# A change to a kernel

A Trainium2 kernel in Tile for eight cores. Each change is traced through the code before it is run; then its result is given, and at the end why.

## The inputs

From the reference program:

~~~python
D_MODEL = 1024
BATCH = 1
SEQ = 2048
DEPTH = 1
CHUNK = 64
Q_BLOCK = 128
EPS = 1e-6
D_MIX = D_MODEL
M_HEADS = 4
M_WIDTH = D_MIX // 2
M_HEAD_DIM = M_WIDTH // M_HEADS
CONV_WIDTH = 4
A_HEADS = 4
A_WIDTH = D_MIX - M_WIDTH
A_HEAD_DIM = A_WIDTH // A_HEADS
A_QK_DIM = A_HEAD_DIM // 2
IN_SIZES = (2 * M_WIDTH, M_WIDTH, M_WIDTH, M_HEADS, M_HEADS, A_WIDTH, A_WIDTH, A_WIDTH)
IN_COLS = sum(IN_SIZES)
IN_SPLITS = tuple(int(s) for s in np.cumsum(IN_SIZES)[:-1])
N_GROUPS = 4
EXPERTS_PER_GROUP = 8
N_EXPERTS = N_GROUPS * EXPERTS_PER_GROUP
TOP_K = 2
D_EXPERT = D_MODEL // 2
MOE_BLOCK = 256
kernel_name = 'hymba_mlstm_diffattn_hmoe_block'
_drawn_inputs = setup_float32
def setup_float32(seed: int = 0) -> dict:
    key = jax.random.key(0)
    ks = jax.random.split(key, 24)
    nrm = jax.random.normal
    f32 = jnp.float32
    L = DEPTH
    gain = lambda k, n: 1.0 + 0.01 * nrm(k, (L, n), f32)
    return {
        'x': nrm(ks[0], (BATCH, SEQ, D_MODEL), f32),
        'norm1_w': gain(ks[1], D_MODEL),
        'w_in': nrm(ks[2], (L, D_MODEL, IN_COLS), f32) * D_MODEL ** -0.5,
        'b_igate': 0.1 * nrm(ks[3], (L, M_HEADS), f32),
        'b_fgate': jnp.linspace(3.0, 6.0, M_HEADS, dtype=f32)[None, :] + 0.1 * nrm(ks[4], (L, M_HEADS), f32),
        'conv_w': nrm(ks[5], (L, CONV_WIDTH, 2 * M_WIDTH), f32) * CONV_WIDTH ** -0.5,
        'conv_b': 0.01 * nrm(ks[6], (L, 2 * M_WIDTH), f32),
        'm_norm_w': gain(ks[7], M_HEAD_DIM),
        'q_norm_w': gain(ks[8], A_QK_DIM),
        'k_norm_w': gain(ks[9], A_QK_DIM),
        'lambda_q1': 0.1 * nrm(ks[10], (L, A_QK_DIM), f32),
        'lambda_k1': 0.1 * nrm(ks[11], (L, A_QK_DIM), f32),
        'lambda_q2': 0.1 * nrm(ks[12], (L, A_QK_DIM), f32),
        'lambda_k2': 0.1 * nrm(ks[13], (L, A_QK_DIM), f32),
        'a_norm_w': gain(ks[14], A_HEAD_DIM),
        'w_out': nrm(ks[15], (L, D_MIX, D_MODEL), f32) * D_MIX ** -0.5,
        'norm2_w': gain(ks[16], D_MODEL),
        'w_group': nrm(ks[17], (L, D_MODEL, N_GROUPS), f32) * D_MODEL ** -0.5,
        'b_group': 0.01 * nrm(ks[18], (L, N_GROUPS), f32),
        'w_expert': nrm(ks[19], (L, D_MODEL, N_EXPERTS), f32) * D_MODEL ** -0.5,
        'b_expert': 0.01 * nrm(ks[20], (L, N_EXPERTS), f32),
        'w_gate': nrm(ks[21], (L, N_EXPERTS, D_MODEL, D_EXPERT), f32) * D_MODEL ** -0.5,
        'w_up': nrm(ks[22], (L, N_EXPERTS, D_MODEL, D_EXPERT), f32) * D_MODEL ** -0.5,
        'w_down': nrm(ks[23], (L, N_EXPERTS, D_EXPERT, D_MODEL), f32) * D_EXPERT ** -0.5,
    }
def setup_float32(seed=0):
    import zlib
    import numpy as np
    out = dict(_drawn_inputs(seed))
    spreads = {}
    factors = {'b_igate': 64.0,
     'conv_b': 4.506,
     'm_norm_w': 3.869,
     'q_norm_w': 5.106,
     'k_norm_w': 4.231,
     'lambda_q1': 5.857,
     'a_norm_w': 4.498,
     'norm2_w': 3.208,
     'b_group': 5.835,
     'b_expert': 4.807}
    for name, (base, spread) in spreads.items():
        noise = np.random.default_rng([zlib.crc32(name.encode()), seed]).standard_normal(out[name].shape)
        drawn = base * np.exp(spread * noise) if base else spread * noise
        out[name] = __import__('jax').numpy.asarray(drawn.astype(out[name].dtype))
    for name, factor in factors.items():
        out[name] = (out[name] * factor).astype(out[name].dtype)
    return out
def setup_inputs():
    return {k: jnp.asarray(v).astype(jnp.bfloat16) for k, v in setup_float32(0).items()}
~~~

## The kernel

This version passes the check below. Parts that the changes do not touch are left out, as marked.

~~~python
import math
from contextlib import ExitStack
import concourse.bass as bass
from concourse import mybir
A = mybir.AluOpType
AF = mybir.ActivationFunctionType
AX = mybir.AxisListType
F32 = mybir.dt.float32
BF = mybir.dt.bfloat16
F16 = mybir.dt.float16
I32 = mybir.dt.int32
U32 = mybir.dt.uint32
GROUPS = [list(range(8))]
DBG = False
EPS = 1e-6
CAP = 128
XC = 64
NEG = -30000.0
def input_shard_spec():
    return {}
def kernel(tc, ins, outs):
    nc = tc.nc
    V, S, G, T = nc.vector, nc.scalar, nc.gpsimd, nc.tensor
# ... lines 24 to 27 left out
    def dump(name, ap, shape, dt=F32):
        if DBG:
            d = nc.dram_tensor("dbg_" + name, list(shape), dt, kind="Internal")
            dma(out=d[tuple(slice(None) for _ in shape)], in_=ap)
    xall = [nc.dram_tensor(f"xall{a}", [1024, 1024], BF, kind="Internal") for a in range(2)]
    pc = [nc.dram_tensor(f"pc{a}", [1024, 1024], BF, kind="Internal") for a in range(2)]
    es = ExitStack()
    with es:
        per = es.enter_context(tc.sbuf_pool(name="per", bufs=1))
        ps = es.enter_context(tc.psum_pool(name="ps", bufs=2))
        sm = es.enter_context(tc.sbuf_pool(name="sm", bufs=2))
        def pst(tag, shape, dt=F32):
            return ps.tile(shape, dt, name="ps_" + tag, tag=tag)
        identf = per.tile([128, 128], F32, name="identf")
        G.memset(identf[:], 0.0)
        G.affine_select(out=identf[:], in_=identf[:], compare_op=A.not_equal, fill=1.0, base=0, pattern=[[-1, 128]], channel_multiplier=1)
        identb = per.tile([128, 128], BF, name="identb")
        V.tensor_copy(identb[:], identf[:])
        identh = per.tile([128, 128], F16, name="identh")
        V.tensor_copy(identh[:], identf[:])
        onesf = per.tile([128, 128], F32, name="onesf")
        V.memset(onesf[:], 1.0)
        onesh = per.tile([128, 128], F16, name="onesh")
        V.memset(onesh[:], 1.0)
        us = per.tile([128, 128], F32, name="us")
        G.affine_select(out=us[:], in_=onesf[:], compare_op=A.is_gt, fill=0.0, base=0, pattern=[[1, 128]], channel_multiplier=-1)
        cmask = per.tile([128, 4, 128], BF, name="cmask")
        G.memset(cmask[:], 0.0)
        G.affine_select(out=cmask[:], in_=cmask[:], compare_op=A.is_ge, fill=NEG, base=0, pattern=[[0, 4], [1, 128]], channel_multiplier=-1)
        mrow = per.tile([1, 2, 128], F16, name="mrow")
# ... lines 58 to 60 left out
        mhalf = per.tile([128, 16], F32, name="mhalf")
        V.memset(mhalf[:], -0.5)
        iota8 = per.tile([128, 8], F32, name="iota8")
        G.iota(iota8[:], pattern=[[1, 8]], base=0, channel_multiplier=0, allow_small_or_imprecise_dtypes=True)
        zer16 = per.tile([128, 128], F32, name="zer16")
        V.memset(zer16[:], 0.0)
        pidf = per.tile([128, 1], F32, name="pidf")
        V.tensor_copy(pidf[:], iota8[:, bass.ds(pid, 1)])
        i88 = per.tile([128, 4], F32, name="i88")
        V.tensor_scalar(out=i88[:], in0=iota8[:, 0:4], scalar1=8.0, scalar2=None, op0=A.mult)
        pg4 = per.tile([128, 4], F32, name="pg4")
        V.tensor_scalar(out=pg4[:], in0=i88[:], scalar1=pidf[:], scalar2=None, op0=A.add)
        usm1 = per.tile([128, 128], F16, name="usm1")
        V.tensor_scalar(out=usm1[:], in0=us[:], scalar1=-1.0, scalar2=None, op0=A.add)
        def rsqrt_into(outt, x, scale, eps, n):
            t = sm.tile([128, 16], F32, name="rst", tag="rst")
            V.tensor_scalar(out=t[:, 0:n], in0=x, scalar1=scale, scalar2=eps, op0=A.mult, op1=A.add)
            G.tensor_tensor(out=outt, in0=t[:, 0:n], in1=mhalf[:, 0:n], op=A.pow)
        def run(*gens):
            for g in gens:
                for _ in g:
                    pass
        def step(g, n=1):
            for _ in range(n):
                next(g, None)
        ENG = {mybir.EngineType.PE, mybir.EngineType.DVE, mybir.EngineType.Activation, mybir.EngineType.Pool}
# ... lines 87 to 91 left out
        oh16 = pB.tile([16, 16, 128], F16, name="oh16")
# ... lines 93 to 95 left out
        def load_x(i):
            t = pb2.tile([128, 1024], BF, name="xin", tag="xin", bufs=6)
            dma(out=t[:], in_=x[i * 128:(i + 1) * 128, :])
            xts.append(t)
        load_x(0)
        vr = per.tile([28, 128], BF, name="vr")
        dma(out=vr[0:8, :], in_=ins["norm1_w"][0].rearrange("(k p) -> k p", p=128))
        wv = ins["w_in"][0].rearrange("(k p) n -> p k n", p=128)
        wA = pP.tile([128, 8, 386], BF, name="wA")
        wG = pP.tile([128, 8, 8], BF, name="wG")
        wB = pP.tile([128, 8, 256], BF, name="wB")
# ... lines 107 to 116 left out
        bqk = pP.tile([128, 2, 64], BF, name="bqk")
# ... lines 118 to 128 left out
        bgt = per.tile([128, 2, 4], BF, name="bgt")
        dma(out=bgt[:, 0, :], in_=ins["b_igate"][0].partition_broadcast(128))
        dma(out=bgt[:, 1, :], in_=ins["b_fgate"][0].partition_broadcast(128))
        lamv = pP.tile([128, 4, 64], BF, name="lamv")
        for k, nme in enumerate(["lambda_q1", "lambda_k1", "lambda_q2", "lambda_k2"]):
            dma(out=lamv[:, k, :], in_=ins[nme][0].partition_broadcast(128))
        brb = per.tile([128, 36], BF, name="brb")
        dma(out=brb[:, 0:4], in_=ins["b_group"][0].partition_broadcast(128))
        dma(out=brb[:, 4:36], in_=ins["b_expert"][0].partition_broadcast(128))
        w2b = per.tile([128, 1024], BF, name="w2b")
        dma(out=w2b[:], in_=ins["norm2_w"][0].partition_broadcast(128))
        wrb = per.tile([128, 8, 36], BF, name="wrb")
        dma(out=wrb[:, :, 0:4], in_=ins["w_group"][0].rearrange("(k p) n -> p k n", p=128))
        dma(out=wrb[:, :, 4:36], in_=ins["w_expert"][0].rearrange("(k p) n -> p k n", p=128))
        xo = per.tile([128, 2, 1024], BF, name="xo")
        for a in range(2):
            dma(out=xo[:, a, :], in_=x[bass.ds(pid * 128 + a * 1024, 128), :])
        eg, eu, ed = {}, {}, {}
        def load_expert(pool, g, which="gu", gate=False):
            for nme, key, dct in (("g", "w_gate", eg), ("u", "w_up", eu)):
                if nme in which:
                    t = pool.tile([128, 8, 512], BF, name=f"e{nme}{g}")
                    if gate:
                        G.tensor_copy(t[0:1, 0, 0:1], rcv[1][0:1, 0, 0:1])
                    dma(out=t[:], in_=ins[key][0][bass.ds(pid + 8 * g, 1)].rearrange("e (k p) f -> p (e k) f", p=128))
                    dct[g] = t
        def load_down(pool, g):
            td = pool.tile([128, 4, 1024], BF, name=f"ed{g}")
            dma(out=td[:], in_=ins["w_down"][0][bass.ds(pid + 8 * g, 1)].rearrange("e (k p) f -> p (e k) f", p=128))
            ed[g] = td
        x1 = [per.tile([128, 1024], F32, name=f"x1{a}") for a in range(2)]
        zt = x1[0][:, 0:512].bitcast(BF)
        V.memset(x1[0][:, 0:512], 0.0)
        vc = per.tile([128, 28], F32, name="vc")
# ... lines 163 to 165 left out
        w1s = per.tile([128, 8], F32, name="w1s")
        V.tensor_scalar(out=w1s[:], in0=vc[:, 0:8], scalar1=32.0, scalar2=None, op0=A.mult)
        cw = per.tile([128, 10], F32, name="cw")
        wan = per.tile([128, 1], F32, name="wan")
        wqk = pP.tile([128, 64], F32, name="wqk")
        lp = pP.tile([128, 2, 64], F32, name="lp")
        lsum = per.tile([128, 2], F32, name="lsum")
        lexp = per.tile([128, 2], F32, name="lexp")
        neglam = per.tile([128, 1], F32, name="neglam")
        gb = per.tile([128, 2], F32, name="gb")
        brt = per.tile([128, 36], F32, name="brt")
        wr = per.tile([128, 8, 36], F32, name="wr")
# ... lines 178 to 193 left out
        oh8 = pP.tile([8, 4, 128], F16, name="oh8")
        oh8s = pP.tile([8, 4], F32, name="oh8s")
        V.tensor_reduce(out=oh8s[:], in_=identf[0:8, 0:8].rearrange("p (j h) -> p j h", h=2), axis=AX.X, op=A.add)
        V.tensor_copy(oh8[:], oh8s[:].unsqueeze(2).to_broadcast([8, 4, 128]))
        ss = pB.tile([128, 16], F32, name="ss")
        rs = pB.tile([128, 16], F32, name="rs")
        vx = pB.tile([128, 16, 129], F16, name="vx")
        mm = pB.tile([128, 16, 2, 65], F16, name="mm")
        gt = pB.tile([128, 16, 2], F32, name="gt")
        pre = [pP.tile([128, 3 + 2048], F16, name=f"pre{s}") for s in range(2)]
        qkT = [pB.tile([128, 2048], F16, name=f"qkT{s}") for s in range(2)]
        xT, QK, KB, QB, SD, rbs, qks, t4s = [], [], [], [], [], {}, {}, {}
        whi = pP.tile([128, 8, 386], F16, name="whi")
        wlo = pP.tile([128, 8, 130], F16, name="wlo")
        wB16 = pP.tile([128, 8, 256], F16, name="wB16")
        def stage_x(g):
            xTg = pb2.tile([128, 8, 512], BF, name="xT", tag="xT")
            xT.append(xTg)
            for j in range(4):
# ... lines 213 to 217 left out
                junk = pb2.tile([128, 1024], BF, name="junk", tag="junk")
                S.activation(out=junk[:], in_=xts[i][:], func=AF.Square, accum_out=ss[:, i:i + 1])
            t4 = pb2.tile([128, 4], F32, name="t4", tag="t4", bufs=3)
# ... lines 221 to 223 left out
            rhl = pb2.tile([128, 4, 2], F16, name="rhl", tag="rhl")
# ... lines 225 to 227 left out
        def stage_proj(g):
            xTg = xT[g]
            qk = pb2.tile([128, 4, 130], F32, name="qk", tag="qk")
# ... lines 231 to 245 left out
        def stage_qk(g):
            qk = qks[g]
            qv = qk[:, :, 0:128].rearrange("p j (c f) -> p j c f", c=2)
            sq = pb2.tile([128, 4, 2, 64], F32, name="sq", tag="sq", bufs=1)
            S.activation(out=sq[:], in_=qv, func=AF.Square)
            s8 = pb2.tile([128, 8], F32, name="s8", tag="s8")
            V.tensor_reduce(out=s8[:], in_=sq[:].rearrange("p j c f -> p (j c) f"), axis=AX.X, op=A.add)
            e4 = pb2.tile([128, 4], F32, name="e4", tag="e4")
            V.tensor_scalar(out=e4[:], in0=t4s[g][:], scalar1=64 * EPS, scalar2=None, op0=A.mult)
            V.tensor_tensor(out=s8[:].rearrange("p (j c) -> p j c", c=2), in0=s8[:].rearrange("p (j c) -> p j c", c=2), in1=e4[:].unsqueeze(2).to_broadcast([128, 4, 2]), op=A.add)
            rn = pb2.tile([128, 8], F32, name="rn", tag="rn")
            G.tensor_tensor(out=rn[:], in0=s8[:], in1=mhalf[:, 0:8], op=A.pow)
            rnv = rn[:].rearrange("p (j c) -> p j c", c=2)
            qn = pb2.tile([128, 4, 2, 64], F32, name="qn", tag="qn")
            V.tensor_tensor(out=qn[:], in0=qv, in1=rnv.unsqueeze(3).to_broadcast([128, 4, 2, 64]), op=A.mult)
            qw = pb2.tile([128, 4, 64], F32, name="qw", tag="qw")
            G.tensor_tensor(out=qw[:], in0=qn[:, :, 0, :], in1=wqk[:].unsqueeze(1).to_broadcast([128, 4, 64]), op=A.mult)
            SA = pb2.tile([128, 4, 2, 64], F16, name="SA", tag="SA")
            SB = pb2.tile([128, 4, 2, 64], F16, name="SB", tag="SB")
            SC = pb2.tile([128, 4, 65], F16, name="SC", tag="SC")
            SDg = pB.tile([128, 4, 65], F16, name=f"SD{g}")
# ... lines 267 to 273 left out
            QKg = pB.tile([128, 2, 512], F16, name=f"QK{g}")
            KBg = pB.tile([65, 512], F16, name=f"KB{g}")
# ... lines 276 to 286 left out
        def stage_mqk(g):
# ... lines 288 to 290 left out
            rrow = pb2.tile([8, 128], F16, name="rrow", tag="rrow")
# ... lines 292 to 295 left out
            rb = pb2.tile([128, 512], F32, name="rb", tag="rb")
            S.copy(rb[:], prb[:].rearrange("p a b -> p (a b)"))
            for s in range(2):
# ... lines 299 to 304 left out
                y = pb2.tile([128, 512], F32, name="y", tag="y")
# ... lines 306 to 308 left out
                th = pb2.tile([128, 512], F32, name="th", tag="th")
                S.activation(out=th[:], in_=y[:], func=AF.Tanh)
                V.scalar_tensor_tensor(out=qkT[s][:, o:o + 512], in0=th[:], scalar=1.0, in1=y[:], op0=A.add, op1=A.mult)
        snd = [per.tile([128, 8, 192], F16, name=f"snd{a}") for a in range(2)]
        rcv = [per.tile([128, 8, 192], F16, name="rcv")] * 2
        QBs = {}
        def attn_max(g, tag="mm"):
            nmx = pB.tile([128, 4, 4], F32, name="nmx", tag="nmx", bufs=2)
# ... lines 317 to 329 left out
            QBg = pB.tile([65, 512], F16, name="QB", tag="QB", bufs=3)
# ... lines 331 to 333 left out
        def attn(g, lo=0, hi=99):
# ... lines 335 to 341 left out
            def scores(kt):
                kg, kj = divmod(kt, 4)
                q0 = kj * 128 if kg == g else 0
                w = 512 - q0
                pS = pst("s", [128, 512])
                sc[kt] = (pS, q0, w)
                T.matmul(pS[:, 0:w], lhsT=QK[kg][:, 1, kj * 128:(kj + 1) * 128], rhs=QK[g][:, 0, q0:512], start=True, stop=False)
                T.matmul(pS[:, 0:w], lhsT=KB[kg][:, kj * 128:(kj + 1) * 128], rhs=QBg[:, q0:512], start=False, stop=True)
            for kt in range(lo, min(lo + 2, last)):
                scores(kt)
            for kt in range(lo, last):
                kg = kt // 4
                pS, q0, w = sc[kt]
                pT = pB.tile([128, 512], F16, name="pT", tag="pT", bufs=3)
# ... lines 356 to 365 left out
            rl = pB.tile([128, 4], F32, name="rl", tag="rl", bufs=2)
# ... lines 367 to 397 left out
        gif = pB.tile([128, 2, 16], F32, name="gif")
        for k in range(2):
            V.tensor_scalar(out=gif[:, k, :], in0=gt[:, :, k], scalar1=gb[:, k:k + 1], scalar2=None, op0=A.add)
        fab = pB.tile([128, 16], F32, name="fab")
        V.scalar_tensor_tensor(out=fab[:], in0=gif[:, 1, :], scalar=-1.0, in1=gif[:, 1, :], op0=A.mult, op1=A.min)
        fe = pB.tile([128, 16], F32, name="fe")
        S.activation(out=fe[:], in_=fab[:], func=AF.Exp)
        fl = pB.tile([128, 16], F32, name="fl")
        S.activation(out=fl[:], in_=fe[:], func=AF.Ln, bias=1.0)
        V.scalar_tensor_tensor(out=gif[:, 1, :], in0=gif[:, 1, :], scalar=0.0, in1=fl[:], op0=A.min, op1=A.subtract)
# ... lines 408 to 410 left out
        gr = pB.tile([16, 2, 128], F32, name="gr")
        V.tensor_copy(gr[:], pg[:])
        R3 = pB.tile([16, 3, 128], F32, name="R3")
        bi = pB.tile([16, 128], F32, name="bi")
        V.tensor_tensor_scan(out=bi[:], data0=gr[:, 1, :], data1=zer16[0:16, :], initial=0.0, op0=A.add, op1=A.add)
        po1 = pst("tp", [16, 1])
        T.matmul(po1[:], lhsT=us[0:16, 0:16], rhs=bi[:, 127:128], start=True, stop=True)
        off = pB.tile([16, 1], F32, name="off")
        V.tensor_copy(off[:], po1[:])
        V.tensor_scalar(out=R3[:, 2, :], in0=bi[:], scalar1=off[:], scalar2=None, op0=A.add)
        V.tensor_tensor(out=R3[:, 0, :], in0=gr[:, 0, :], in1=R3[:, 2, :], op=A.subtract)
        cm = pB.tile([16, 128], F32, name="cm")
        V.tensor_tensor_scan(out=cm[:], data0=R3[:, 0, :], data1=R3[:, 0, :], initial=0.0, op0=A.max, op1=A.max)
        po2 = pst("tp", [1, 16])
        T.matmul(po2[:], lhsT=cm[:, 127:128], rhs=identf[0:16, 0:16], start=True, stop=True)
        mrw = pB.tile([1, 17], F32, name="mrw")
        V.memset(mrw[:, 0:1], 0.0)
        trow = pB.tile([1, 16], F32, name="trow")
        V.tensor_copy(trow[:], po2[:])
        V.tensor_tensor_scan(out=mrw[:, 1:17], data0=trow[:], data1=trow[:], initial=0.0, op0=A.max, op1=A.max)
        po3 = pst("tp", [16, 1])
        T.matmul(po3[:], lhsT=mrw[:, 0:16], rhs=onesf[0:1, 0:1], start=True, stop=True)
        mpc = pB.tile([16, 1], F32, name="mpc")
        V.tensor_copy(mpc[:], po3[:])
        V.tensor_scalar(out=R3[:, 1, :], in0=cm[:], scalar1=mpc[:], scalar2=None, op0=A.max)
        nml = pB.tile([16, 2, 128], F16, name="nml")
        V.tensor_scalar(out=nml[:, 0, :], in0=R3[:, 1, :], scalar1=-1.0, scalar2=None, op0=A.mult)
        V.scalar_tensor_tensor(out=nml[:, 1, :], in0=R3[:, 1, :], scalar=-1.0, in1=nml[:, 0, :], op0=A.mult, op1=A.subtract)
        pbc = pst("tp", [128, 17])
        T.matmul(pbc[:], lhsT=onesf[0:1, :], rhs=mrw[:], start=True, stop=True)
        mbc = pB.tile([128, 17], F32, name="mbc")
# ... lines 442 to 445 left out
        tok = pB.tile([128, 3, 16], F32, name="tok")
        V.tensor_copy(tok[:], pt3[:])
        LSC = -0.5 * math.log(128.0)
        ab = pB.tile([128, 16], F32, name="ab")
        V.tensor_scalar(out=ab[:], in0=tok[:, 0, :], scalar1=LSC, scalar2=None, op0=A.add)
        ge = pB.tile([128, 4, 16], F32, name="ge")
        V.tensor_tensor(out=ge[:, 0, :], in0=tok[:, 0, :], in1=mbc[:, 1:17], op=A.subtract)
        V.scalar_tensor_tensor(out=ge[:, 1, :], in0=mbc[:, 0:16], scalar=LSC, in1=tok[:, 1, :], op0=A.add, op1=A.subtract)
        V.tensor_tensor(out=ge[:, 2, :], in0=mbc[:, 0:16], in1=mbc[:, 1:17], op=A.subtract)
        V.scalar_tensor_tensor(out=ge[:, 3, :], in0=tok[:, 2, :], scalar=-1.0, in1=tok[:, 1, :], op0=A.mult, op1=A.subtract)
        V.tensor_scalar(out=ge[:, 3, :], in0=ge[:, 3, :], scalar1=85.0, scalar2=None, op0=A.min)
        gx = pB.tile([128, 4, 16], F32, name="gx")
# ... lines 458 to 474 left out
        pd2 = es.enter_context(tc.sbuf_pool(name="pd2", bufs=2))
        esC = ExitStack()
        pC = esC.enter_context(tc.sbuf_pool(name="pC", bufs=2))
        wo = pC.tile([128, 8, 1024], BF, name="wo", bufs=1)
# ... lines 479 to 481 left out
        def mlstm(g):
# ... lines 483 to 486 left out
            ktok = pb2.tile([128, 4, 128], F16, name="ktok", tag="ktok")
            S.copy(ktok[:], pk[:])
            wvt = pb2.tile([128, 4, 65], F16, name="wvt", tag="wvt")
# ... lines 490 to 493 left out
            for j in range(4):
                i = 4 * g + j
                C = pb2.tile([128, 65], F32, name="C", tag="C")
# ... lines 497 to 500 left out
                Ch = pb2.tile([128, 65], F16, name="Ch", tag="Ch", bufs=6)
# ... lines 502 to 508 left out
            D = pb2.tile([128, 4, 128], F32, name="D", tag="D", bufs=1)
# ... lines 510 to 515 left out
            Pm = pb2.tile([128, 4, 128], F16, name="Pm", tag="Pm")
# ... lines 517 to 520 left out
            nt = pb2.tile([128, 4, 65], F32, name="nt", tag="nt", bufs=1)
# ... lines 522 to 528 left out
            ni = pb2.tile([128, 4, 65], F32, name="ni", tag="ni", bufs=1)
# ... lines 530 to 532 left out
            dn = pb2.tile([128, 4], F32, name="dn", tag="dn")
# ... lines 534 to 536 left out
            rc = pb2.tile([128, 4], F32, name="rc", tag="rc")
            V.reciprocal(rc[:], dn[:])
            tg_ = pb2.tile([128, 4, 64], F32, name="tg", tag="tg", bufs=1)
            S.activation(out=tg_[:], in_=mm[:, 4 * g:4 * g + 4, 1, 0:64], func=AF.Tanh, scale=0.5)
            hh = pb2.tile([128, 4, 64], F32, name="hh", tag="hh", bufs=1)
# ... lines 542 to 547 left out
        h2 = [per.tile([128, 1024], BF, name=f"h2{a}") for a in range(2)]
        rt = [per.tile([128, 8], F32, name=f"rt{a}") for a in range(2)]
        rall = per.tile([128, 2, 8, 8], F32, name="rall")
        gp = per.tile([128, 8], F32, name="gp")
# ... lines 552 to 554 left out
        def exchange_in(a):
            with tc.collective(replica_groups=GROUPS, shared_outs=[rcv[a][:]], sems=1) as cc:
                inc = cc.remote_dma_broadcast_einops(rcv[a][:], snd[a][:], remote_sem=cc.sems[0], rearrange="R p S f -> S p R f")
                cc.wait_inc(cc.sems[0], inc, acquire=[rcv[a][:]])
        cst = {}
        def c1(a):
            rv = rcv[a][:].rearrange("p (h c) f -> p h c f", c=2)
            of = pC.tile([128, 4, 128], F32, name="of", tag="of", bufs=1)
            sqa = pC.tile([128, 2, 512], F32, name="sqa", tag="c4", bufs=1)
            s8 = pC.tile([128, 8], F32, name="s8c", tag="s8")
# ... lines 565 to 569 left out
            rn = pC.tile([128, 8], F32, name="rnc", tag="rn")
            rsqrt_into(rn[:], s8[:], 1.0 / 128, EPS, 8)
            yield
            hc = pC.tile([128, 1024], F16, name="hc", tag="hc", bufs=1)
# ... lines 574 to 578 left out
        def c23(a):
# ... lines 580 to 583 left out
            hT = pC.tile([128, 8, 128], F16, name="hT", tag="hT", bufs=1)
# ... lines 585 to 587 left out
            s2 = pC.tile([128, 2], F32, name="s2", tag="s2")
            junk = pC.tile([128, 1024], F16, name="junk2", tag="hc", bufs=1)
            x1T = pC.tile([128, 8, 128], F32, name="x1T", tag="c4", bufs=1)
            def x1t(hf):
                pt = pst("s", [128, 4, 128])
                for k in range(4):
                    kt = hf * 4 + k
                    T.transpose(pt[:, k, :], x1[a][:, kt * 128:(kt + 1) * 128], identf[:])
                S.copy(x1T[:, hf * 4:hf * 4 + 4, :], pt[:])
# ... lines 597 to 608 left out
            s2s = pC.tile([128, 1], F32, name="s2s", tag="s2s")
            V.tensor_tensor(out=s2s[:], in0=s2[:, 0:1], in1=s2[:, 1:2], op=A.add)
            r2 = pC.tile([128, 1], F32, name="r2", tag="r2")
# ... lines 612 to 622 left out
            lg = pC.tile([128, 32], F32, name="lg", tag="lg")
            V.scalar_tensor_tensor(out=lg[:], in0=pl[:, 4:36], scalar=r2[:], in1=brt[:, 4:36], op0=A.mult, op1=A.add)
            m8 = pC.tile([128, 8], F32, name="m8", tag="m8")
            V.max(out=m8[:], in_=gp[:])
            i8 = pC.tile([128, 8], U32, name="i8", tag="i8")
            V.max_index(out=i8[:], in_max=m8[:], in_values=gp[:])
            nm = pC.tile([128, 1], F32, name="nm", tag="nm")
            V.tensor_scalar(out=nm[:], in0=m8[:, 0:1], scalar1=-1.0, scalar2=None, op0=A.mult)
            ee = pC.tile([128, 4], F32, name="ee", tag="ee")
            sg = pC.tile([128, 1], F32, name="sg", tag="sg")
            S.activation(out=ee[:], in_=gp[:, 0:4], func=AF.Exp, bias=nm[:], accum_out=sg[:])
            g8 = pC.tile([128, 1], F32, name="g8", tag="g8")
            V.tensor_scalar(out=g8[:], in0=i8[:, 0:1], scalar1=8.0, scalar2=None, op0=A.mult)
            ohg = pC.tile([128, 4], F32, name="ohg", tag="ohg")
            V.tensor_scalar(out=ohg[:], in0=i88[:], scalar1=g8[:], scalar2=None, op0=A.is_equal)
            el = pC.tile([128, 4, 8], F32, name="el", tag="el")
            V.tensor_tensor(out=el[:], in0=lg[:].rearrange("p (g e) -> p g e", g=4), in1=ohg[:].unsqueeze(2).to_broadcast([128, 4, 8]), op=A.mult)
            e8 = pC.tile([128, 8], F32, name="e8", tag="e8")
            V.tensor_reduce(out=e8[:], in_=el[:].rearrange("p g e -> p e g"), axis=AX.X, op=A.add)
            t8 = pC.tile([128, 8], F32, name="t8", tag="t8")
            V.max(out=t8[:], in_=e8[:])
            dd = pC.tile([128, 1], F32, name="dd", tag="dd")
            V.tensor_tensor(out=dd[:], in0=t8[:, 1:2], in1=t8[:, 0:1], op=A.subtract)
            S.activation(out=dd[:], in_=dd[:], func=AF.Exp)
            j8 = pC.tile([128, 8], U32, name="j8", tag="j8")
            V.max_index(out=j8[:], in_max=t8[:], in_values=e8[:])
            V.tensor_scalar(out=rt[a][:, 0:2], in0=j8[:, 0:2], scalar1=g8[:], scalar2=None, op0=A.add)
            dv = pC.tile([128, 1], F32, name="dv", tag="dv")
# ... lines 651 to 655 left out
        def exchange_h2(a, n):
            ns = slice(n * 512, (n + 1) * 512)
            xo_v = xall[a][:, ns].rearrange("(r p) d -> p r d", r=8)
            with tc.collective(replica_groups=GROUPS, shared_outs=[xall[a][:, ns]], sems=1) as cc:
                inc = cc.remote_dma_broadcast_einops(xo_v, h2[a][:, ns], remote_sem=cc.sems[0], repeat="R p d -> S p R d")
                cc.wait_inc(cc.sems[0], inc, acquire=[xall[a][:, ns]])
        def exchange_rt(a):
            with tc.collective(replica_groups=GROUPS, shared_outs=[rall[:, a]], sems=1, stream="rt") as cc:
                inc = cc.remote_dma_broadcast_einops(rall[:, a], rt[a][:], remote_sem=cc.sems[0], repeat="R p e -> S p R e")
                cc.wait_inc(cc.sems[0], inc, acquire=[rall[:, a]])
        iot = pM.tile([128, 4 * CAP], F16, name="iot")
        G.iota(iot[:], pattern=[[301, 4], [1, CAP]], base=1, channel_multiplier=0, allow_small_or_imprecise_dtypes=True)
        goff = pM.tile([128, 4], F32, name="goff")
        G.iota(goff[:], pattern=[[301, 4]], base=1, channel_multiplier=0, allow_small_or_imprecise_dtypes=True)
        rstm = pM.tile([128, 4, 8], F32, name="rstm")
        V.memset(rstm[:], 1.0)
        V.memset(rstm[:, :, 0:1], 0.0)
        val = pM.tile([128, 2, 8, 4], F16, name="val")
        G.iota(val[:, :, :, 0], pattern=[[0, 2], [128, 8]], base=0, channel_multiplier=1, allow_small_or_imprecise_dtypes=True)
        G.memset(val[:, :, :, 3:4], 1.0)
        NXB = (1024 - CAP) // XC
        iox = pM.tile([128, 4, NXB], F32, name="iox")
        G.iota(iox[:], pattern=[[0, 4], [XC, NXB]], base=CAP, channel_multiplier=0, allow_small_or_imprecise_dtypes=True)
        def slot_index(psl, nb, rows=128):
            idx = pM.tile([rows, nb], I32, name=f"idx{nb}", tag=f"idx{nb}", bufs=1)
            V.tensor_copy(idx[:], psl[:, :, 0])
            return idx
        def finish_slots(psl, nb, sidx, wsl, rows=128):
            sv = pM.tile([rows, nb, 4], F32, name=f"sv{nb}", tag=f"sv{nb}", bufs=1)
            V.tensor_copy(sv[:], psl[:])
            sif = pM.tile([rows, nb], F32, name=f"sif{nb}", tag=f"sif{nb}", bufs=1)
            V.tensor_scalar(out=sif[:], in0=sv[:, :, 3], scalar1=-4096.0, scalar2=4096.0, op0=A.mult, op1=A.add)
            V.tensor_tensor(out=sidx[:], in0=sif[:], in1=sv[:, :, 0], op=A.add)
            V.tensor_tensor(out=wsl[:], in0=sv[:, :, 1], in1=sv[:, :, 2], op=A.add)
        disp = {}
        def dispatch_tiles(a):
            mt = lambda name, shape, dt=F32: pM.tile(shape, dt, name=f"{name}{a}")
            disp[a] = dict(xg=[pd2.tile([128, 1024], BF, name="xg", tag="xg", bufs=4) for _ in range(4)], sidx=mt("sidx", [128, 4], I32),
                           wsl=mt("wsl", [128, 4]), cb=mt("cb", [128, 5]), nxi=mt("nxi", [128, 1], I32), osl=mt("osl", [128, 8]))
        def dispatch(a, tag):
            o = disp[a]
            mt = lambda name, shape, dt=F32: pM.tile(shape, dt, name=name, tag=name, bufs=1)
            ra = rall[:, a]
            va = val[:, a]
            eq = mt("eq", [128, 2, 4, 8])
            V.tensor_tensor(out=eq[:], in0=ra[:, :, 0:2].rearrange("p t k -> p k t").unsqueeze(2).to_broadcast([128, 2, 4, 8]),
                            in1=pg4[:].unsqueeze(1).unsqueeze(3).to_broadcast([128, 2, 4, 8]), op=A.is_equal)
            mk = mt("mk", [128, 4, 8], F16)
            V.tensor_tensor(out=mk[:], in0=eq[:, 0], in1=eq[:, 1], op=A.add)
# ... lines 705 to 707 left out
            pcu = pst(tag, [128, 4, 9])
            T.matmul(pcu[:, :, 0:8], lhsT=onesh[:], rhs=incl[:], start=True, stop=False, skip_group_check=True)
            T.matmul(pcu[:, :, 0:8], lhsT=usm1[:], rhs=mk[:], start=False, stop=True, skip_group_check=True)
            T.matmul(pcu[:, :, 8:9], lhsT=onesh[:], rhs=incl[:, :, 7:8], start=False, stop=True, skip_group_check=True)
            eqw = mt("eqw", [128, 2, 4, 8])
            V.tensor_tensor(out=eqw[:], in0=ra[:, :, 2:4].rearrange("p t k -> p k t").unsqueeze(2).to_broadcast([128, 2, 4, 8]), in1=eq[:], op=A.mult)
            ws = mt("ws", [128, 8])
            V.tensor_reduce(out=ws[:], in_=eqw[:].rearrange("p k g t -> p t (k g)"), axis=AX.X, op=A.add)
            V.tensor_scalar(out=va[:, :, 1], in0=ws[:], scalar1=0.5, scalar2=None, op0=A.mult)
            V.scalar_tensor_tensor(out=va[:, :, 2], in0=ws[:], scalar=0.5, in1=va[:, :, 1], op0=A.mult, op1=A.subtract)
            yield
            key = mt("key", [128, 4, 8])
            V.scalar_tensor_tensor(out=key[:], in0=pcu[:, :, 0:8], scalar=300.0, in1=goff[:].unsqueeze(2).to_broadcast([128, 4, 8]), op0=A.min, op1=A.add)
            V.tensor_tensor(out=key[:], in0=key[:], in1=mk[:], op=A.mult)
            sl = mt("sl", [128, 8])
            V.tensor_reduce(out=sl[:], in_=key[:].rearrange("p g t -> p t g"), axis=AX.X, op=A.add)
            psl = pst(tag, [128, 4, 4])
            for t in range(8):
                oh = pd2.tile([128, 4 * CAP], F16, name="oh", tag="oh", bufs=2)
                V.tensor_scalar(out=oh[:], in0=iot[:], scalar1=sl[:, t:t + 1], scalar2=None, op0=A.is_equal)
                for sb in range(4):
                    T.matmul(psl[:, sb, :], lhsT=oh[:, sb * 128:(sb + 1) * 128], rhs=va[:, t, :], start=(t == 0 and sb == 0), stop=(t == 7), skip_group_check=True)
                if t == 3:
                    yield
            idx = slot_index(psl, 4)
            for g in range(4):
                G.indirect_dma_start(out=o["xg"][g][:], out_offset=None, in_=xall[a][:, :], in_offset=bass.IndirectOffsetOnAxis(ap=idx[:, g:g + 1], axis=0))
            yield
            finish_slots(psl, 4, o["sidx"], o["wsl"])
            pos = mt("pos", [128, 4, 9])
            V.tensor_copy(pos[:], pcu[:])
            yield
            ex = mt("ex", [128, 4, NXB])
            V.tensor_tensor(out=ex[:], in0=pos[:, :, 8:9].to_broadcast([128, 4, NXB]), in1=iox[:], op=A.is_gt)
# ... lines 742 to 748 left out
            ox = mt("ox", [128, 4, 8])
            V.scalar_tensor_tensor(out=ox[:], in0=pos[:, :, 0:8], scalar=float(CAP), in1=mk[:], op0=A.is_ge, op1=A.mult)
            cbs = mt("cbs", [128, 4])
            V.tensor_scalar(out=cbs[:], in0=cb[:, 0:4], scalar1=float(XC), scalar2=1.0 - CAP, op0=A.mult, op1=A.add)
            ov = mt("ov", [128, 4, 8])
            V.tensor_tensor(out=ov[:], in0=pos[:, :, 0:8], in1=cbs[:].unsqueeze(2).to_broadcast([128, 4, 8]), op=A.add)
# ... lines 755 to 759 left out
        def turn(xg, n=CAP):
            xgT = pd2.tile([128, 8, n], BF, name=f"xgT{n}", tag=f"xgT{n}", bufs=2 if n == CAP else 1)
            pt = pst("tp", [128, 8, n], BF)
            for kt in range(8):
                T.transpose(pt[:, kt, :], xg[0:n, kt * 128:(kt + 1) * 128], identb[0:n, 0:n])
            V.tensor_copy(xgT[:], pt[:])
            return xgT
        def up(key, xgT, wg, wu, n=CAP):
            hid = pd2.tile([128, 4, CAP], BF, name="hid", tag="hid")
            hids[key] = hid
            pg_ = pst("mm", [128, 4, n])
            pu_ = pst("s", [128, 4, n])
            for f in range(4):
                for kt in range(8):
                    T.matmul(pg_[:, f, :], lhsT=wg[:, kt, f * 128:(f + 1) * 128], rhs=xgT[:, kt, :], start=(kt == 0), stop=(kt == 7))
                for kt in range(8):
                    T.matmul(pu_[:, f, :], lhsT=wu[:, kt, f * 128:(f + 1) * 128], rhs=xgT[:, kt, :], start=(kt == 0), stop=(kt == 7))
                yield
                if f % 2 == 1:
                    fs = slice(f - 1, f + 1)
                    sl_ = pd2.tile([128, 2, CAP], F32, name="sl_", tag="sl_")
                    S.activation(out=sl_[:, :, 0:n], in_=pg_[:, fs, :], func=AF.Tanh, scale=0.5)
                    V.scalar_tensor_tensor(out=sl_[:, :, 0:n], in0=sl_[:, :, 0:n], scalar=1.0, in1=pg_[:, fs, :], op0=A.add, op1=A.mult)
                    V.tensor_tensor(out=hid[:, fs, 0:n], in0=pu_[:, fs, :], in1=sl_[:, :, 0:n], op=A.mult)
                    yield
        def down(key, a, wd, sidx, wsl, n=CAP):
            hid = hids[key]
            y = pd2.tile([128, 1024], BF, name="yo", tag="yo")
            for h in range(2):
# ... lines 789 to 791 left out
                if h == 0:
                    S.activation(out=y[0:n, 0:512], in_=py[:], func=AF.Copy, scale=wsl)
                    yield
                else:
                    V.tensor_scalar(out=y[0:n, 512:1024], in0=py[:], scalar1=wsl, scalar2=None, op0=A.mult)
            G.indirect_dma_start(out=pc[a][:, :], out_offset=bass.IndirectOffsetOnAxis(ap=sidx, axis=0), in_=y[0:n, :], in_offset=None, bounds_check=1023, oob_is_err=False)
            yield
        def ffn_up(a, g, xgT):
            return up((a, g), xgT, eg[g], eu[g])
        def ffn_down(a, g):
            o = disp[a]
            yield from down((a, g), a, ed[g], o["sidx"][:, g:g + 1], o["wsl"][:, g:g + 1])
        xs, xw = {}, {0: {}}
        def extra_prep(a, tag, ctr=None):
            o = disp[a]
            mt = lambda name, shape, dt=F32: pM.tile(shape, dt, name=name, tag=name, bufs=1)
            osl, cbx = o["osl"], mt("cbx", [128, 4])
            if ctr is None:
                V.tensor_scalar(out=cbx[:], in0=o["cb"][:, 1:5], scalar1=0.0, scalar2=None, op0=A.is_le)
            else:
                osl = mt("sls", [128, 8])
                V.tensor_scalar(out=osl[:], in0=o["osl"][:], scalar1=ctr[:], scalar2=None, op0=A.subtract)
                V.tensor_scalar(out=cbx[:], in0=o["cb"][:, 1:5], scalar1=float(XC), scalar2=ctr[:], op0=A.mult, op1=A.is_le)
            oh = pd2.tile([128, 8, XC], F16, name="oh", tag="oh", bufs=2)
            V.tensor_tensor(out=oh[:], in0=iot[:, 0:XC].unsqueeze(1).to_broadcast([128, 8, XC]), in1=osl[:].unsqueeze(2).to_broadcast([128, 8, XC]), op=A.is_equal)
            gf = mt("gf", [128, 1])
            V.tensor_reduce(out=gf[:], in_=cbx[:], axis=AX.X, op=A.add)
            V.tensor_scalar(out=gf[:], in0=gf[:], scalar1=3.0, scalar2=8.0, op0=A.min, op1=A.mult)
            ei = mt("ei%s" % (a if ctr is None else "L"), [128, 1], I32)
            V.tensor_tensor(out=ei[:], in0=gf[:], in1=pidf[:], op=A.add)
            xs[a] = (None, None, None, ei)
            yield
            psl = pst(tag, [XC, 1, 4])
            for t in range(8):
                T.matmul(psl[:, 0, :], lhsT=oh[:, t, :], rhs=val[:, a, t, :], start=(t == 0), stop=(t == 7))
            idx = slot_index(psl, 1, XC)
            xg = pd2.tile([XC, 1024], BF, name="xg5", tag="xg5", bufs=1) if ctr is None else pd2.tile([XC, 1024], BF, name="xgl", tag="yo")
            G.indirect_dma_start(out=xg[:], out_offset=None, in_=xall[a][:, :], in_offset=bass.IndirectOffsetOnAxis(ap=idx[:, 0:1], axis=0))
            sf = a if ctr is None else "L"
            sidx, wsl = mt(f"xsidx{sf}", [XC, 1], I32), mt(f"xwsl{sf}", [XC, 1])
            finish_slots(psl, 1, sidx, wsl, XC)
            xs[a] = (xg, sidx, wsl, ei)
        def extra_expert(a):
            return nc.values_load(xs[a][3][0:1, 0:1], engines=[mybir.EngineType.SP], min_val=0, max_val=31)
        def load_extra(e, w, which, gate=None):
            for nme in which:
                t, key = w[nme], {"g": "w_gate", "u": "w_up", "d": "w_down"}[nme]
                if gate is not None:
                    G.tensor_copy(t[0:1, 0, 0:1], gate)
                dma(out=t[:], in_=ins[key][0][bass.ds(e, 1)].rearrange("e (k p) f -> p (e k) f", p=128))
        def extra_up(a):
            return up(("x", a), turn(xs[a][0], XC), xw[a]["g"], xw[a]["u"], XC)
        def extra_down(a):
            yield from down(("x", a), a, xw[a]["d"], xs[a][1][:, 0:1], xs[a][2][:, 0:1], XC)
        def more_blocks(a):
            n = nc.values_load(disp[a]["nxi"][0:1, 0:1], min_val=0, max_val=16)
            keep = xs.get(a), xw[a]
            with tc.If(n > 1, preferred_fallthrough_block=False):
                xw[a] = xw[0]
                ctr = pM.tile([128, 1], F32, name=f"ctr{a}")
                V.memset(ctr[:], float(XC))
                with tc.For_i(1, n, 1):
                    run(extra_prep(a, "mm", ctr))
                    load_extra(extra_expert(a), xw[0], "gud")
                    run(extra_up(a), extra_down(a))
                    V.tensor_scalar(out=ctr[:], in0=ctr[:], scalar1=float(XC), scalar2=None, op0=A.add)
            xs[a], xw[a] = keep
        def ret_in(a, rp):
            src = pc[a][:, :].rearrange("(s p) d -> p s d", s=8)
            with tc.collective(replica_groups=GROUPS, shared_outs=[rp[0][:], rp[1][:]], sems=2) as cc:
                incs = [cc.remote_dma_broadcast_einops(rp[n][:], src[:, :, n * 512:(n + 1) * 512], remote_sem=cc.sems[n], rearrange="R p S d -> S p R d") for n in range(2)]
                for n in range(2):
                    cc.wait_inc(cc.sems[n], incs[n], acquire=[rp[n][:]])
        def ret_sum(a, rp):
            fo = [pR.tile([128, 512], BF, name=f"fo{a}{n}", tag=f"fo{n}") for n in range(2)]
            for n in range(2):
                pf = pst("o", [128, 512])
                for r in range(8):
                    T.matmul(pf[:], lhsT=identb[:], rhs=rp[n][:, r, :], start=(r == 0), stop=(r == 7))
                V.tensor_tensor(out=fo[n][:], in0=pf[:], in1=x1[a][:, n * 512:(n + 1) * 512], op=A.add)
            return fo
        def ret_out(a, rp, ev):
            fo = ret_sum(a, rp)
            with tc.collective(replica_groups=GROUPS, shared_outs=[ev[0][:], ev[1][:]], sems=2, stream="ret") as cc:
                incs = [cc.remote_dma_broadcast_einops(ev[n][:], fo[n][:], remote_sem=cc.sems[n], repeat="R p d -> S p R d") for n in range(2)]
                for n in range(2):
                    cc.wait_inc(cc.sems[n], incs[n], acquire=[ev[n][:]])
            for n in range(2):
                dma(out=out[0, a * 1024:(a + 1) * 1024, n * 512:(n + 1) * 512].rearrange("(r p) d -> p r d", r=8), in_=ev[n][:])
        exchange_in(0)
        attn_max(2)
        run(c1(0))
        attn(2, 0, 6)
        run(c23(0))
        attn(2, 6)
        attn_max(3)
        mlstm(2)
        mlstm(3)
        dispatch_tiles(0)
        run(dispatch(0, "mm"))
        run(extra_prep(0, "mm"))
        attn(3)
        exchange_in(1)
        esB.close()
        pD = es.enter_context(tc.sbuf_pool(name="pD", bufs=1, side="right", reuse_waits="tile"))
        with tc.manual_schedule(engines=ENG):
            load_expert(pD, 2, "u", gate=True)
            load_down(pD, 2)
            load_expert(pD, 3)
            load_down(pD, 3)
            xw[0].update({n: pD.tile([128, 8, 512], BF, name="x" + n) for n in "gu"})
            xg = disp[0]["xg"]
            xt0 = turn(xg[0])
            xt1 = turn(xg[1])
            u = [ffn_up(0, 0, xt0), ffn_up(0, 1, xt1)]
            d = [ffn_down(0, g) for g in range(4)]
            k1, k2 = c1(1), c23(1)
# ... lines 909 to 911 left out
            step(u[1], 3)
            run(k1)
            step(u[1], 3)
            step(k2)
            run(d[0])
            step(k2, 2)
            xt2 = turn(xg[2])
            step(k2)
            step(d[1])
            run(k2)
            esC.close()
            pR = es.enter_context(tc.sbuf_pool(name="pR", bufs=1, reuse_waits="tile"))
            rp = [pR.tile([128, 8, 512], BF, name=f"rp{n}") for n in range(2)]
            xw[0]["d"] = pR.tile([128, 4, 1024], BF, name="xd")
            xe = extra_expert(0)
            load_extra(xe, xw[0], "gud", rall[0:1, 1, 0, 0:1])
            run(d[1])
            xt3 = turn(xg[3])
            dispatch_tiles(1)
            u2, u3 = ffn_up(0, 2, xt2), ffn_up(0, 3, xt3)
            dp = dispatch(1, "tp")
            step(u2, 5)
            step(dp)
            step(u2)
            step(d[2])
            step(u3)
            step(dp)
            step(u3, 2)
            step(dp)
            run(d[2])
            step(u3, 3)
            step(dp)
            xe_t = turn(xs[0][0], XC)
            ux = up(("x", 0), xe_t, xw[0]["g"], xw[0]["u"], XC)
            step(ux, 3)
            run(d[3])
            step(ux, 3)
            xg = disp[1]["xg"]
            xt0 = turn(xg[0])
            run(extra_down(0))
            run(dp)
        xw[1] = {"g": eg[0], "u": eu[0], "d": ed[0]}
        more_blocks(0)
        more_blocks(1)
        ret_in(0, rp)
        with tc.manual_schedule(engines=ENG):
            u = [ffn_up(1, 0, xt0)]
            p1 = extra_prep(1, "tp")
            step(p1)
            step(u[0], 3)
            xt1 = turn(xg[1])
            step(u[0], 3)
            run(p1)
            xe1 = extra_expert(1)
            load_extra(xe1, xw[1], "gu")
            u1 = ffn_up(1, 1, xt1)
            step(u1, 3)
            run(ffn_down(1, 0))
            load_extra(xe1, xw[1], "d")
            xt2 = turn(xg[2])
            step(u1, 3)
            u2 = ffn_up(1, 2, xt2)
            step(u2, 3)
            run(ffn_down(1, 1))
            xt3 = turn(xg[3])
            step(u2, 3)
            ret_out(0, rp, (eg[1], eu[1]))
            u3 = ffn_up(1, 3, xt3)
            step(u3, 3)
            run(ffn_down(1, 2))
            xt = turn(xs[1][0], XC)
            step(u3, 3)
            ux = up(("x", 1), xt, xw[1]["g"], xw[1]["u"], XC)
            step(ux, 3)
            run(ffn_down(1, 3))
            step(ux, 3)
            run(extra_down(1))
            ret_in(1, rp)
            ret_out(1, rp, (xw[0]["g"], xw[0]["u"]))
~~~

## The check

Each version is built for the chip and then run in the instruction-level simulator with its race detector on. The run must end, and the outputs must be finite and agree with the reference within bounds. A version can fail by a data race, a semaphore race, a deadlock, NaN or inf, wrong values, a read of memory that it has not written, or a refusal by the build. The simulator fills memory that was never written with NaN and refuses most reads of bytes that still belong to an earlier tile. Tile gives a tile its slot at its first write; tiles of one tag take their slots in the order in which the code first writes them, while other ready work may be reordered; a deadlock over slots is found when the kernel is built. The race detector takes semaphore waits and drains, with what follows from them, as order. Queue order serves between TensorE's matmuls and transposes, except in the row-tile case below; on another engine it does not order a compute instruction's write after an earlier compute instruction's read, whatever the distance. It also counts as data races, when nothing orders them, two engines on one PSUM bank and 32-partition quadrant, reads included; two matmuls from different row tiles of one tiling mode into one bank and quadrant; and two Pool instructions in which different Q7 cores both read or both write the same 16 partitions, the cores being counted from each operand's start partition. A wait on an engine's compute instruction covers its earlier compute instructions. Most reads of SBUF or PSUM bytes last written under another tensor's name are refused, padding included.

## Change 1, to the kernel above

~~~diff
--- before.py
+++ after.py
@@ -722,13 +722,19 @@
             sl = mt("sl", [128, 8])
             V.tensor_reduce(out=sl[:], in_=key[:].rearrange("p g t -> p t g"), axis=AX.X, op=A.add)
             psl = pst(tag, [128, 4, 4])
+            ohs = {}
+            def onehot(t):
+                ohs[t] = pd2.tile([128, 4 * CAP], F16, name="oh", tag="oh", bufs=2)[:] if a == 0 else rp[0][:, t, :].bitcast(F16)
+                V.tensor_scalar(out=ohs[t], in0=iot[:], scalar1=sl[:, t:t + 1], scalar2=None, op0=A.is_equal)
+            if a == 1:
+                for t in range(8):
+                    onehot(t)
+                yield
             for t in range(8):
-                oh = pd2.tile([128, 4 * CAP], F16, name="oh", tag="oh", bufs=2)
-                V.tensor_scalar(out=oh[:], in0=iot[:], scalar1=sl[:, t:t + 1], scalar2=None, op0=A.is_equal)
+                if a == 0:
+                    onehot(t)
                 for sb in range(4):
-                    T.matmul(psl[:, sb, :], lhsT=oh[:, sb * 128:(sb + 1) * 128], rhs=va[:, t, :], start=(t == 0 and sb == 0), stop=(t == 7), skip_group_check=True)
-                if t == 3:
-                    yield
+                    T.matmul(psl[:, sb, :], lhsT=ohs[t][:, sb * 128:(sb + 1) * 128], rhs=va[:, t, :], start=(t == 0 and sb == 0), stop=(t == 7), skip_group_check=True)
             idx = slot_index(psl, 4)
             for g in range(4):
                 G.indirect_dma_start(out=o["xg"][g][:], out_offset=None, in_=xall[a][:, :], in_offset=bass.IndirectOffsetOnAxis(ap=idx[:, g:g + 1], axis=0))
@@ -900,6 +906,8 @@
             load_expert(pD, 3)
             load_down(pD, 3)
             xw[0].update({n: pD.tile([128, 8, 512], BF, name="x" + n) for n in "gu"})
+            xe = extra_expert(0)
+            load_extra(xe, xw[0], "g")
             xg = disp[0]["xg"]
             xt0 = turn(xg[0])
             xt1 = turn(xg[1])
@@ -923,44 +931,46 @@
             pR = es.enter_context(tc.sbuf_pool(name="pR", bufs=1, reuse_waits="tile"))
             rp = [pR.tile([128, 8, 512], BF, name=f"rp{n}") for n in range(2)]
             xw[0]["d"] = pR.tile([128, 4, 1024], BF, name="xd")
-            xe = extra_expert(0)
-            load_extra(xe, xw[0], "gud", rall[0:1, 1, 0, 0:1])
+            load_extra(xe, xw[0], "u", rall[0:1, 1, 0, 0:1])
             run(d[1])
             xt3 = turn(xg[3])
             dispatch_tiles(1)
             u2, u3 = ffn_up(0, 2, xt2), ffn_up(0, 3, xt3)
             dp = dispatch(1, "tp")
-            step(u2, 5)
+            step(u2, 2)
+            step(dp)
+            step(u2, 2)
             step(dp)
             step(u2)
+            step(dp)
+            load_extra(xe, xw[0], "d", disp[1]["xg"][3][0:1, 0:1])
+            step(u2)
+            step(u3, 3)
             step(d[2])
-            step(u3)
-            step(dp)
-            step(u3, 2)
             step(dp)
             run(d[2])
+            xe_t = turn(xs[0][0], XC)
             step(u3, 3)
-            step(dp)
-            xe_t = turn(xs[0][0], XC)
+            run(dp)
             ux = up(("x", 0), xe_t, xw[0]["g"], xw[0]["u"], XC)
             step(ux, 3)
             run(d[3])
-            step(ux, 3)
             xg = disp[1]["xg"]
             xt0 = turn(xg[0])
+            step(ux, 3)
+            xw[1] = {"g": eg[0], "u": eu[0], "d": ed[0]}
+            u = [ffn_up(1, 0, xt0)]
+            step(u[0], 2)
             run(extra_down(0))
-            run(dp)
-        xw[1] = {"g": eg[0], "u": eu[0], "d": ed[0]}
+            step(u[0])
+            xt1 = turn(xg[1])
+            step(u[0], 3)
         more_blocks(0)
         more_blocks(1)
         ret_in(0, rp)
         with tc.manual_schedule(engines=ENG):
-            u = [ffn_up(1, 0, xt0)]
             p1 = extra_prep(1, "tp")
             step(p1)
-            step(u[0], 3)
-            xt1 = turn(xg[1])
-            step(u[0], 3)
             run(p1)
             xe1 = extra_expert(1)
             load_extra(xe1, xw[1], "gu")
~~~

### Trace

1. Hunks in order.
 - `dispatch`: for `a == 0` the one-hots stay in pd2 tag "oh". For `a == 1` all eight go into `rp[0][:, t, :].bitcast(F16)`, followed by a yield. The yield at `t == 3` goes.
 - Block head: `xe = extra_expert(0)` and an ungated load of `xw[0]["g"]`.
 - Block middle: "u" is gated on `rall`, and "d" is gated on `disp[1]["xg"][3]` after the third step of `dp`. `dp` runs to its end earlier; `xe_t` and `xt0` move.
 - Block tail: `ffn_up(1, 0)` and `xt1` move in front of `more_blocks`. Tags affected: hid, xgT128, sl_, tp, mm, s.

2. Shape and dtype of the borrowed buffer. `rp[0]` is [128, 8, 512] BF. One slice is 512 two-byte elements, and `4 * CAP` is 512, so each one-hot fills exactly one slice. The F16 view keeps the element size; `iot`, `va` and the view are all F16, and `sl[:, t:t + 1]` is an fp32 per-partition scalar. A VectorE write into SBUF and a TensorE read of it are legal. SBUF grows by nothing.

3. Is `rp` bound when it is used? `dispatch` closes over the kernel's local `rp`. The `a == 0` run takes the other arm of the conditional. `dp` is first stepped after `rp = [pR.tile(...)...]`, and the generator body does not start before that. The name resolves.

4. Are the bytes written under the right name? `onehot(t)` for t = 0, 3, 7 writes slices 0, 3, 7 of tile `rp[0]`, and the matmul reads `ohs[t]` of the same tile. All 128 partitions and 512 columns are written before the reads. The space came from pC, closed before pR opens with `reuse_waits="tile"`, so the VectorE write is the tile's first write and takes the waits. Closed.

5. Can a peer write `rp[0]` while TensorE still reads one-hots? `ret_in(0, rp)` declares `shared_outs=[rp[0][:], rp[1][:]]` and comes later in the code. The one-hot matmuls are accesses to that tile, so the local readiness of this output depends on them, and peers wait for a collective's ready signal. The kernel already relies on this hazard elsewhere: `ret_in(1, rp)` overwrites what the `ret_sum` matmuls read. After `ret_in(0)`, all 8 x 512 columns are fresh BF data before `ret_sum` reads them. Closed by the shared_outs declaration.

6. Yields of `dp`, as far as printed: #1 after `va`, #2 after the eight one-hots, #3 after the four gathers, #4 after `pos`, then the end. Lines inside `dispatch` are left out; the old step counts agree with no further yield before `pos`. New order: u2 x2, #1, u2 x2, #2, u2, #3, the "d" load, u2, u3 x3, d[2], #4.

7. PSUM tag tp has two buffers. `pcu` lives from #1 to #4, and `psl` from #3 to #4 (`finish_slots`, then `V.tensor_copy(pos[:], pcu[:])`). Does any `turn` fall between #1 and #4? `xt3` precedes #1, and `xe_t` comes after #4. None falls inside, so two slots suffice. `run(dp)` after `xe_t` works from `pos` in its printed lines.

8. Gate of "d". `G.tensor_copy(t[0:1, 0, 0:1], gate)` reads `xg[3][0, 0]`. The gather into `xg[3]` was traced in #3, so the byte is written under that tile's name, and its wait is generated. The four a=0 xg tiles have been read by `xt0`..`xt3` before `dispatch_tiles(1)`, so the four slots of tag xg free up. The copied element is then overwritten by the DMA. Pool waits for that gather, which needs `xall[1]`; peers send it without needing anything from this point. No cycle.

9. Ungated "g". The `ei` of `xs[0]` came from `run(extra_prep(0, "mm"))`, well before. The load into `xw[0]["g"]` waits for the space of esB like the loads of expert 3 before it. Its first reader is `ux`, and its next writer is in `more_blocks(0)`; both accesses are traced. The gate carried no data. The register is used for "u" and "d" too, still on the same engine as before.

10. hid has two buffers. `up` yields six times: f=0, f=1 twice, f=2, f=3 twice.
 - u2 makes 2+2+1+1 = 6 steps. Its hid is one slot, and u3 takes the slot freed by `run(d[1])`.
 - `run(d[2])` precedes `ux`, whose hid takes u2's slot. `run(d[3])` precedes u[0], whose hid takes u3's slot. `extra_down(0)` then frees the ux slot.
 - hid(1,0) now lives across both `more_blocks`. Could these run out? Each loop body makes one hid and consumes it in `extra_down`. Slots come from a free pool, so the free one serves loop 0, loop 1 and then u1. u1 stops after three steps, and `ffn_down(1, 0)` frees the other before u2. A slot is always available.

11. Other tiles across the Ifs. xgT128 holds `xt1`, while u[0] has read `xt0` before them; their predecessors `xt2` and `xt3` are finished, since u2 and u3 each made six steps. The loops use xgT64, which `ux` has released. u[0] makes 2+1+3 = 6 steps, so pg_ and pu_ are evacuated before the Ifs. `xgl` and `y` share the two yo slots, both free by then. Closed.

12. Order of weights. `xw[1]` aliases `eg[0]`, `eu[0]`, `ed[0]`. u[0] has read eg[0] and eu[0] before `load_extra(xe1, xw[1], "gu")`, and `ed[0]` is reloaded only after `run(ffn_down(1, 0))`. `more_blocks(1)` finds `xw[1]` set, and swaps to `xw[0]` only after the a=0 extra expert is through. It needs `nxi`, and `run(dp)` has finished.

13. VectorE in-order check: the one-hots at #2 need only `sl`, `iot` and the pC release; c1(1) and c23(1) were run to the end before. The oh tag is now used by `dispatch(0)` and `extra_prep` only. PE reaches #3 after VectorE's one-hots in code order, so no cross wait forms.

14. Weighing: no fault is met. Left-out lines of `dispatch`, `down` and `c23` are not judged. The riskiest new access is the one-hot use of `rp[0]` ahead of the peers' writes, closed by `shared_outs=[rp[0][:], rp[1][:]]` in `ret_in`. The second risk is hid(1,0) live across the Ifs, closed by the free second slot. The forecast is a pass.

Verdict before the run: it passes the check (chance of passing: 80 in 100).

### Result

The version passed the check.

## Why change 1 passed

A near version deadlocked:

~~~text
concourse.bass_interp.DeadlockException: Deadlock detected!
Tile ps_mm_3367 (needed by I-3341, BassTileConditionalBlock from kernel.py::855) is waiting for a slot of tag 'mm' of pool 'ps' (bufs=2); only 1 of that tag's slots is held (by ps_mm_3276), but this control-flow block can't start until as many are free as its body uses.
If the tiles on a line above must be live at the same time, raise bufs= for their tag or give some of them another tag.
Core 0, ins I-3520, BassTileConditionalBlock from kernel.py::855 deadlocked waiting for instruction I-3477, InstMatmult from kernel.py::782 to complete in instruction I-3520
[cut]
~~~

From that version to this one:

~~~diff
--- before.py
+++ after.py
@@ -963,14 +963,13 @@
             step(u[0], 2)
             run(extra_down(0))
+            step(u[0])
+            xt1 = turn(xg[1])
+            step(u[0], 3)
         more_blocks(0)
         more_blocks(1)
         ret_in(0, rp)
         with tc.manual_schedule(engines=ENG):
-            step(u[0])
             p1 = extra_prep(1, "tp")
             step(p1)
-            step(u[0], 3)
-            xt1 = turn(xg[1])
-            step(u[0], 3)
             run(p1)
             xe1 = extra_expert(1)
~~~

The place most likely to break is `u = [ffn_up(1, 0, xt0)]`, which now starts before `more_blocks(0)`. Its `pg_ = pst("mm", [128, 4, n])` holds one of the two slots of tag mm until the last SiLU reads it, and `up` reaches that point only at its sixth step.

The body under `tc.If` uses mm twice in printed lines: `psl` of `extra_prep(a, "mm", ctr)` and `pg_` of `extra_up(a)`. The rule that decides comes from the message: a control-flow block "can't start until as many are free as its body uses". Two must therefore be free at entry.

The near version made two of the six steps before the blocks and left four behind them. One slot stayed held ("held by ps_mm_3276"): `pg_` of that generator, the only mm tile whose last read the moved lines bring ahead of the blocks. The block waited for the slot, and the work that would finish its use, the remaining matmuls and then the last SiLU reads, came after the block; I-3477, an `InstMatmult` from a matmul line of `up`, is probably not part of it: its number lies between those of the two blocks of line 855, I-3341 and I-3520, so it is likely a matmul of `extra_up` inside the first block, for which the second block waits in turn.

The passing version puts `step(u[0])`, `xt1 = turn(xg[1])` and `step(u[0], 3)` ahead of `more_blocks(0)`. That makes 2 + 1 + 3 = 6 steps, so both mm slots can fall free. The hid tile of this expert still lives across the blocks, but the body needs only one of hid's two slots. In the kernel before the change, the generator was created after both blocks.

On a chip. No chip run of this version is shown, and a pass in the simulator leaves that open.

The trace in hindsight. The forecast was right. Step 11 decided it: "u[0] makes 2+1+3 = 6 steps, so pg_ and pu_ are evacuated before the Ifs." That is the condition the near version missed. Step 11 does not count the body's two mm tiles or state that they must be free at entry, and step 14 ranks `rp[0]` and hid above this risk. The pass settles the hid doubt of step 10 for the build: one held slot leaves enough. Step 6 rests in part on unprinted lines of `dispatch`, inferred from the old step counts.

To carry over. When a generator's work is moved ahead of a Tile `If`, count for each tag the slots the body uses and the other slots still held at entry by work that finishes only after the block; the sum must fit in `bufs`.
